# A change to a kernel

A Trainium2 kernel in raw Bass. Each change is traced through the code before it is run; then its result is given, and at the end why.

## The inputs

From the reference program:

~~~python
D_MODEL = 1024
BATCH = 1
SEQ = 256
DEPTH = 1
DEC_BATCH = 8
DEC_SEQ = 1
PAST_LEN = 2048
PAGE_SIZE = 128
N_META = 16
D_MIX = 2 * D_MODEL
D_SSM = D_MIX // 2
D_CONF = D_MIX - D_SSM
SSD_HEAD_DIM = 64
SSD_HEADS = D_SSM // SSD_HEAD_DIM
SSD_GROUPS = 2
SSD_STATE = 128
SSD_CONV = 4
SSD_CONV_DIM = D_SSM + 2 * SSD_GROUPS * SSD_STATE
CHUNK = 128
CONF_WIDTH = 31
N_EXPERTS = 32
TOP_K = 4
D_FF = D_MODEL
SWIGLU_LIMIT = 7.0
SWIGLU_ALPHA = 1.702
MOE_BLOCK = 128
EPS = 1e-5
D_IN_PROJ = D_SSM + SSD_CONV_DIM + SSD_HEADS + 2 * D_CONF
kernel_name = 'hymba_ssd_conformer_moe_step'
F32 = jnp.float32
~~~

The reference program's inputs, by name, type and shape:

~~~text
x_prompt: float32 [1, 256, 1024]
x_sample: float32 [8, 1, 1024]
state_ssm: float32 [1, 8, 16, 64, 128]
state_ssd_conv: float32 [1, 8, 3, 1536]
state_conf_conv: float32 [1, 8, 30, 1024]
meta_tokens: float32 [16, 1024]
g_mix: float32 [1, 1024]
w_in: float32 [1, 1024, 4624]
conv_ssd_w: float32 [1, 4, 1536]
conv_ssd_b: float32 [1, 1536]
dt_bias: float32 [1, 16]
a_log: float32 [1, 16]
d_skip: float32 [1, 16]
g_ssd_norm: float32 [1, 1024]
conv_conf_w: float32 [1, 31, 1024]
conv_conf_b: float32 [1, 1024]
ln_conf_g: float32 [1, 1024]
ln_conf_b: float32 [1, 1024]
w_out: float32 [1, 2048, 1024]
g_ffn: float32 [1, 1024]
w_router: float32 [1, 1024, 32]
b_router: float32 [1, 32]
w_gate: float32 [1, 32, 1024, 1024]
b_gate: float32 [1, 32, 1024]
w_up: float32 [1, 32, 1024, 1024]
b_up: float32 [1, 32, 1024]
w_down: float32 [1, 32, 1024, 1024]
b_down: float32 [1, 32, 1024]
g_final: float32 [1024]
~~~

## The kernel

This version passes the check below. Parts that the changes do not touch are left out, as marked.

~~~python
from contextlib import ExitStack
import concourse.bass as bass
from concourse import mybir
from concourse.alu_op_type import AluOpType as ALU
F32 = mybir.dt.float32
I32 = mybir.dt.int32
U32 = mybir.dt.uint32
ACT = mybir.ActivationFunctionType
AX = mybir.AxisListType.X
P = 128
D = 1024
KT = D // P
META, SEQ, NB = 16, 256, 8
TP = META + SEQ
T = TP + NB
TN = SEQ + NB
HEADS, HD, NST, GROUPS = 16, 64, 128, 2
HPG = HEADS // GROUPS
XBC = D + 2 * GROUPS * NST
XT_ = XBC // P
CW, SW = 31, 4
NE, TOPK = 32, 4
CAP = 128
HALF = 64
QUAR, NSMALL = 32, 16
OVER = (TN * TOPK) // (CAP + 1) + NSMALL
EPS = 1e-5
LIMIT, ALPHA = 7.0, 1.702
FAR = 4096.0
COL_Z, COL_X, COL_DT, COL_VAL, COL_GATE = 0, D, D + XBC, D + XBC + HEADS, 2 * D + XBC + HEADS
X_TILE, Z_TILE, TILES = 2 * KT, 2 * KT + XT_, 3 * KT + XT_
NCH = TILES // 4
TILE_COLS = ([c + P * m for m in range(KT) for c in (COL_VAL, COL_GATE)] + [COL_X + P * m for m in range(XT_)]
             + [COL_Z + P * m for m in range(KT)])
VEC_PARTS = (("gmx", KT), ("gxb", XT_), ("gsn", KT), ("gcb", KT), ("glg", KT), ("glb", KT), ("gff", KT), ("gxw", SW * XT_),
             ("cw", KT * CW), ("wdt", KT * HEADS), ("wr", KT * NE), ("brt", NE), ("dtb", HEADS), ("aneg", HEADS), ("dsk", KT))
VEC_AT, VECS = {}, 0
# ... lines 38 to 40 left out
def build(nc, I, O):
    ctx = ExitStack()
    with ctx:
        def sb(name, n, dt=F32):
            return ctx.enter_context(nc.sbuf_tensor(name, [P, n], dt))
        def sem(name):
            return ctx.enter_context(nc.semaphore(name))
        def view(t, off, *dims):
            n = 1
            for d in dims:
                n *= d
            a = t[:, off:off + n]
            if len(dims) == 1:
                return a
            names = "abc"[:len(dims)]
            return a.rearrange("p (" + " ".join(names) + ") -> p " + " ".join(names),
                               **dict(zip(names, dims)))
        def flat(ap):
            names = " ".join("abcd"[:len(ap.shape) - 1])
            return ap.rearrange(f"p {names} -> p ({names})")
        def bc(ap, axis, n):
            a = ap.unsqueeze(axis)
            s = list(a.shape)
            s[axis] = n
            return a.to_broadcast(s)
        PIECE = 2 * D
        NP = 12
# ... lines 68 to 71 left out
        ps = ctx.enter_context(nc.psum_tensor("ps", [P, 8, 512], F32))
        PAD = CW - 1 - META
# ... lines 74 to 95 left out
        NST_IN = 4
# ... lines 97 to 99 left out
        def sm(*dims):
            n = 1
            for d in dims:
                n *= d
            v = view(small, so[0], *dims)
            so[0] += n
            return v
        ident, tri, tri_s, ones, mean_w = sm(P), sm(P), sm(P), sm(P), sm(P)
        vecs = sm(VECS)
        def vec(name, *dims):
            a = vecs[:, VEC_AT[name][0]:VEC_AT[name][1]]
            if not dims:
                return a
            names = "ab"[:len(dims)]
            return a.rearrange("p (" + " ".join(names) + ") -> p " + " ".join(names), **dict(zip(names, dims)))
        gmx, gxb, gsn, gcb, glg, glb, gff = (vec(n) for n in ("gmx", "gxb", "gsn", "gcb", "glg", "glb", "gff"))
        xw, cw = vec("gxw", SW, XT_), vec("cw", KT, CW)
# ... lines 117 to 135 left out
        xg, ys = view(extra, 4096, D), view(extra, 5120, D)
        xT, hT_e = view(extra, 6144, D), view(extra, 7168, D)
        brow = view(acts, 0, D)
        oh = view(acts, D, HALF)
# ... lines 140 to 149 left out
        SG = view(acts, D + 256, TN)
        S = view(acts, 9872, 3, CAP)
# ... lines 152 to 170 left out
        hsq = view(acts, 7792 + 1024, D)
        names = ("consts x_lo x_hi vec_loaded sq_a sq_v stat_mm xr_ready uT_ready win_done gsig_ready glu_done csmp_loaded xsmp_loaded "
                 "dt_mm dt_v dt_exp dt_ready ctap_ready conv_done xtap_ready xtail_out xconv_done xs_pre xa_ready z_out "
                 "acum_mm meta_v meta_exp decb_ready xtok_mm xdt_ready cb_mm acb_mm d_ready e_ready ce_ready m_ready xdec_ready "
                 "y_mm st_mm y_ready hT_ready hT_out kept_out mean_mm cent_ready csq_ready var_mm lr_ready norm_ready conf_ready "
                 "xs_tr dtx_ready dtx_out sh_new sh_y sy_ready yg_ready ysq_ready yvar_mm yr_ready yn_ready "
                 "wo_y_landed wo_conf_landed wo_used wo_mm acc_ready h_tr hsq_ready hr_v hstd_ready xn_ready lg_mm nm_ready topexp "
                 "gates_ready pos_mm cnt_ready ht_done ht_ready xt_done xt_ready xg_out oh_ready "
                 "rows_zeroed rows_loaded late_loaded xg_done sg_tr pick_done gp_ready sc_done gate_done g_ready hdn_ready "
                 "y_back p_ready acc_done s_ready rank_ready sg_ready sort_mm order_ready o_list sig_ready gate_used piece_used o_tab f_ready f_out f_rd iota_ready").split()
        ev = {n: sem(n) for n in names}
        landed = [sem(f"pair_landed{i}") for i in range(NP // 2)]
        win_landed = [sem(f"win_landed{i}") for i in range(5)]
        st_in = [sem(f"state_landed{s}") for s in range(NST_IN)]
        spread_in = [sem(f"spread_landed{s}") for s in range(NST_IN)]
        sh_out = [sem(f"state_out{s}") for s in range(NST_IN)]
        block = ctx.enter_context(nc.Block())
        WIN_BUF = (0, 1, 2, 3, 4, 0, 1, 2, 3)
        WIN_PLACE = ((extra, 0), (extra, 4096), (ring, 16384), (ring, 20480), (ring, 12288))
        def win(c):
            t, o = WIN_PLACE[WIN_BUF[c]]
            return view(t, o, KT, 512)
        def win_row(c):
            t, o = WIN_PLACE[WIN_BUF[c]]
            return view(t, o, KT * 512)
        def tile_bank(j):
            return 3 * (j % 2) if j >= Z_TILE else j % 6
        def wout(q):
            return view(ring if q < 4 else extra, (16384 if q < 4 else 0) + (q % 4) * PIECE, 2, D)
        def wout_row(q):
            return view(ring if q < 4 else extra, (16384 if q < 4 else 0) + (q % 4) * PIECE, PIECE)
        def piece(p):
            return view(ring, p * PIECE, 2, D)
        def pair_row(q):
            return view(ring, 2 * q * PIECE, 2 * PIECE)
        dtx_d = nc.dram_tensor("dtx_rows", (NB, D), F32, kind="Internal").ap()
        expert_w = I["w_experts"]
        def expert_pair(e, q):
            return expert_w[bass.ds(e, 1), q].rearrange("o p n -> p (o n)")
        tok = [(0, P), (P, P), (2 * P, NB)]
        NR = CW - 1
        CONV_SETS = ((0, 1), (2, 3), (4, 5, 6, 7))
        ROUNDS = NR * len(CONV_SETS)
        UNIT_R = ((71, 72, 74, 75), (75, 76, 78, 79), (79, 80, 82, 83), (83, 84, 86, 87))
        UNIT_Z = (2, 4, 5, 7, 8)
        @block.sync
        def _(sp):
            for h, e_ in enumerate(("x_lo", "x_hi")):
                sp.dma_start(flat(xT_in[:, 4 * h:4 * h + 4, :]), I["x_cm"][:, 4 * T * h:4 * T * (h + 1)]).then_inc(ev[e_], 16)
            def load_win(c):
                sp.dma_start(win_row(c), I["w_in_t"][c]).then_inc(win_landed[WIN_BUF[c]], 16)
            def load_wout(q, landed_):
                sp.dma_start(wout_row(q), I["w_out_t"][q]).then_inc(landed_, 16)
            def prefetch(q):
                sp.dma_start(pair_row(q), expert_pair(0, q)).then_inc(landed[q], 16)
            def load_state(b):
                sp.dma_start(flat(state[b % NST_IN]), I["state_t"][b]).then_inc(st_in[b % NST_IN], 16)
# ... lines 228 to 251 left out
            def spread(b):
                sp.dma_start(flat(dtxb[b % NST_IN]), dtx_d[b].partition_broadcast(P)).then_inc(spread_in[b % NST_IN], 16)
# ... lines 254 to 284 left out
            sp.dma_start(brow[96:96 + NE, :], I["b_up"]).then_inc(ev["rows_loaded"], 16)
            sp.wait_ge(ev["wo_used"], 1)
            for q in range(4):
                sp.dma_start(ys[QUAR * q:QUAR * q + NE, 0:256], I["b_down"][:, 256 * q:256 * (q + 1)]
                             ).then_inc(ev["y_back"], 16)
            sp.dma_start(gfin, I["g_final"].partition_broadcast(P)).then_inc(ev["late_loaded"], 16)
            sp.wait_ge(ev["order_ready"], 1)
            with sp.Fori(0, NE - 1) as i:
                e = sp.value_load(order[0:1, bass.ds(i + 2, 1)], min_val=0, max_val=NE - 1)
                sp.wait_ge(ev["gate_used"], i + 1)
                for q in range(2):
                    sp.dma_start(pair_row(q), expert_pair(e, q)).then_inc(landed[q], 16)
                for q in range(2, NP // 2):
                    sp.wait_ge(ev["piece_used"], i * 8 + 2 * q - 2)
                    sp.dma_start(pair_row(q), expert_pair(e, q)).then_inc(landed[q], 16)
            sp.wait_ge(ev["o_tab"], 1)
            n_over = sp.value_load(otab[0:1, OVER:OVER + 1], min_val=0, max_val=OVER)
            with sp.If(n_over > 0):
                sp.wait_ge(ev["o_list"], 1)
                with sp.Fori(0, OVER) as j:
                    with sp.If(j < n_over):
                        e = sp.value_load(otab[0:1, bass.ds(j, 1)], min_val=0, max_val=NE - 1)
                        sp.wait_ge(ev["piece_used"], j * 8 + NE * 8)
                        for q in range(NP // 2):
                            sp.dma_start(pair_row(q), expert_pair(e, q)).then_inc(landed[q], 16)
            sp.wait_ge(ev["f_ready"], 3)
            sp.dma_start(O["y_p"][0, 0:P], hout[:, 0, :]).then_inc(ev["f_out"], 16)
            sp.dma_start(O["y_p"][0, P:2 * P], hout[:, 1, :]).then_inc(ev["f_out"], 16)
            sp.dma_start(O["y_s"].rearrange("b o d -> (b o) d"), hout[0:NB, 2, :]).then_inc(ev["f_out"], 16)
            sp.wait_ge(ev["f_out"], 48)
            sp.wait_ge(ev["hT_out"], 16)
            sp.wait_ge(ev["kept_out"], 64)
        @block.gpsimd
        def _(g):
# ... lines 319 to 331 left out
            nc.gpsimd.iota(iota_f, [[1, P]], base=0, channel_multiplier=0,
                           allow_small_or_imprecise_dtypes=True).then_inc(ev["iota_ready"], 1)
            g.wait_ge(ev["yvar_mm"], 1)
            g.drain()
# ... lines 336 to 351 left out
        def _(a):
# ... lines 353 to 363 left out
            def gate_out(m):
                a.wait_ge(ev["win_done"], 2 * m + 2)
                if m >= 2:
                    a.wait_ge(ev["glu_done"], m - 1)
                act(sgt[:, m % 2, :], ps[:, tile_bank(2 * m + 1), 0:T], ACT.Sigmoid).then_inc(ev["gsig_ready"], 1)
            def first_wide_tap(m):
                a.wait_ge(ev["glu_done"], m + 1)
                act(conv[:, m, 0:SEQ], cbuf[:, m, 0:SEQ], ACT.Identity, scale=cw[:, m, 0:1], bias=gcb[:, m:m + 1]
                    ).then_inc(ev["ctap_ready"], 1)
# ... lines 373 to 389 left out
            def narrow_first(x):
                b_ = tile_bank(X_TILE + x)
                a.wait_ge(ev["win_done"], X_TILE + x + 1)
                act(xtail[:, x, :], ps[:, b_, TP - (SW - 1):T], ACT.Copy)
                if x == 0:
                    a.wait_ge(ev["xsmp_loaded"], 16)
                act(xsmp[:, x, :, SW - 1], ps[:, b_, TP:T], ACT.Copy).then_inc(ev["xtail_out"], 1)
                act(xa[:, x, 0:TP], ps[:, b_, 0:TP], ACT.Identity, scale=xw[:, SW - 1, x:x + 1], bias=gxb[:, x:x + 1]
                    ).then_inc(ev["xtap_ready"], 1)
            def narrow_silu(x):
                a.wait_ge(ev["xconv_done"], x + 1)
                act(xa[:, x, 0:TP], xa[:, x, 0:TP], ACT.Silu).then_inc(ev["xa_ready"], 1)
# ... lines 402 to 413 left out
            def z_tiles(first, last):
                for z in range(first, last):
                    a.wait_ge(ev["win_done"], Z_TILE + z + 1)
                    act(zT[:, z, :], ps[:, tile_bank(Z_TILE + z), 0:TN], ACT.Silu).then_inc(ev["z_out"], 1)
# ... lines 418 to 468 left out
            act(stat[:, 3, 0:3], stat[:, 0, 0:3], ACT.Copy).then_inc(ev["topexp"], 1)
            def inputs_out(i2, b):
                a.wait_ge(ev["xg_done"], i2 + 1 + b)
                act(xg[:, 512 * b:512 * (b + 1)], ps[:, 4 + b, :], ACT.Copy).then_inc(ev["xg_out"], 1)
            def sigmoid(i2):
                for b in range(2):
                    a.wait_ge(ev["g_ready"], i2 + 1 + b)
                    act(sig[:, 512 * b:512 * (b + 1)], ge[:, 512 * b:512 * (b + 1)], ACT.Sigmoid, scale=ALPHA
                        ).then_inc(ev["sig_ready"], 1)
            def hidden_out(i2, b):
                a.wait_ge(ev["ht_done"], i2 + 1 + b)
                act(hT_e[:, 512 * b:512 * (b + 1)], ps[:, b, :], ACT.Copy).then_inc(ev["ht_ready"], 1)
            def output_out(n):
                a.wait_ge(ev["piece_used"], n * 8 + 8)
                for b in range(2):
                    act(ys[:, 512 * b:512 * (b + 1)], ps[:, 4 + b, :], ACT.Copy).then_inc(ev["y_back"], 1)
            def inputs_out_s(i2):
                a.wait_ge(ev["xg_done"], i2 + 2)
                act(xg[:, 0:256], ps[:, 4, 0:256], ACT.Copy).then_inc(ev["xg_out"], 2)
            def sigmoid_s(i2):
                a.wait_ge(ev["g_ready"], i2 + 2)
                act(sig[:, 0:256], ge[:, 0:256], ACT.Sigmoid, scale=ALPHA).then_inc(ev["sig_ready"], 2)
            def hidden_out_s(i2):
                a.wait_ge(ev["ht_done"], i2 + 2)
                act(hT_e[:, 0:256], ps[:, 0, 0:256], ACT.Copy).then_inc(ev["ht_ready"], 2)
            def output_out_s(n):
                a.wait_ge(ev["piece_used"], n * 8 + 8)
                act(ys[:, 0:256], ps[:, 4, 0:256], ACT.Copy).then_inc(ev["y_back"], 2)
            def gates_out(n):
                a.wait_ge(ev["pick_done"], n + 1)
                act(gp, ps[:, 7, 0:TN], ACT.Copy).then_inc(ev["gp_ready"], 1)
            inputs_out(0, 0)
            inputs_out(0, 1)
            with a.Fori(0, NE // 2) as ii:
# ... lines 503 to 514 left out
                output_out_s(small_)
            a.wait_ge(ev["o_tab"], 1)
            n_over = a.value_load(otab[0:1, OVER:OVER + 1], min_val=0, max_val=OVER)
            with a.If(n_over > 0):
# ... lines 519 to 536 left out
        def _(v):
            V = nc.vector
            TT, TS, STT = V.tensor_tensor, V.tensor_scalar, V.scalar_tensor_tensor
# ... lines 540 to 548 left out
            def wide_conv(first, last):
                for q in range(first, last):
                    tiles, k = CONV_SETS[q // NR], 1 + q % NR
                    if k == 1:
                        v.wait_ge(ev["ctap_ready"], tiles[-1] + 1)
                    for m in tiles:
                        STT(conv[:, m, 0:SEQ], cbuf[:, m, k:k + SEQ], cw[:, m, k:k + 1], conv[:, m, 0:SEQ], ALU.mult, ALU.add)
                    v.drain()
            def glu(m):
                if m == 0:
                    v.wait_ge(ev["csmp_loaded"], 16)
                    v.wait_ge(ev["consts"], 1)
                v.wait_ge(ev["gsig_ready"], m + 1)
                val = ps[:, tile_bank(2 * m), :]
                TT(cbuf[:, m, PAD:PAD + TP], val[:, 0:TP], sgt[:, m % 2, 0:TP], ALU.mult)
                TT(csmp[:, m, :, CW - 1], val[:, TP:T], sgt[:, m % 2, TP:T], ALU.mult).then_inc(ev["glu_done"], 1)
# ... lines 565 to 654 left out
            def rows_of_chunk(n, r, g_):
                v.wait_ge(ev["xtok_mm"], n + 1)
                for h in range(2):
                    TT(xdt[0:r, 8 * h:8 * h + 8, :], ps[0:r, 1 + h, :].rearrange("p (h d) -> p h d", h=HPG),
                       bc(dtt[0:r, g_, 8 * h:8 * h + 8], 2, HD), ALU.mult)
                V.tensor_copy(flat(btok[0:r]), ps[0:r, 7, 0:256]).then_inc(ev["xdt_ready"], 1)
# ... lines 661 to 710 left out
            def decode(b):
                s = state[b % NST_IN]
                v.wait_ge(st_in[b % NST_IN], 16 * (b // NST_IN + 1))
                TT(s, s, bc(decb[:, b, :], 2, HD), ALU.mult)
                v.drain()
                v.wait_ge(spread_in[b % NST_IN], 16 * (b // NST_IN + 1))
                for g_ in range(GROUPS):
                    half = flat(s[:, 8 * g_:8 * g_ + 8, :])
                    h = STT(half, flat(dtxb[b % NST_IN][:, 8 * g_:8 * g_ + 8, :]), xa[:, KT + g_, TP + b:TP + b + 1], half, ALU.mult, ALU.add)
                h.then_inc(ev["sh_new"], 1)
# ... lines 721 to 772 left out
            for j, (c, r) in enumerate(tok):
                V.tensor_copy(topf[0:r, j, :], topi[0:r, j, 0:TOPK])
            v.wait_ge(ev["iota_ready"], 1)
            v.drain()
            for j, (c, r) in enumerate(tok):
# ... lines 778 to 804 left out
            def choose_slots(src, col, width):
                for j, (c, r) in enumerate(tok):
                    h = TS(S[0:r, j, 0:width], iota_f[0:r, 0:width], src[0:r, j, bass.ds(col, 1)], None, ALU.is_equal)
                return h
            def choose_bias(src, col):
                return V.tensor_copy(oh, src[:, bass.ds(col, 1)].to_broadcast([P, HALF]))
            v.wait_ge(ev["kept_out"], 64)
            choose_slots(slotp, 1, CAP).then_inc(ev["s_ready"], 1)
            v.wait_ge(ev["rows_zeroed"], 1)
            choose_bias(pick, 1).then_inc(ev["oh_ready"], 1)
# ... lines 815 to 844 left out
            v.drain()
            V.memset(zero32, 0.0).then_inc(ev["rank_ready"], 1)
            def take_inputs(i2):
                for b in range(2):
                    v.wait_ge(ev["xt_done"], i2 + 1 + b)
                    TT(xT[:, 512 * b:512 * (b + 1)].rearrange("p (c h s) -> p c h s", c=4, h=2),
                       ps[:, 2 + b, :].rearrange("p (c h s) -> p c h s", c=4, h=2),
                       bc(gff.rearrange("p (h c) -> p c h", h=2), 3, HALF), ALU.mult).then_inc(ev["xt_ready"], 1)
            def take_inputs_s(i2):
                v.wait_ge(ev["xt_done"], i2 + 2)
                TT(xT[:, 0:256].rearrange("p (c q s) -> p c q s", c=2, q=4),
                   ps[:, 2, 0:256].rearrange("p (c q s) -> p c q s", c=2, q=4),
                   bc(gff.rearrange("p (q c) -> p c q", q=4), 3, QUAR), ALU.mult).then_inc(ev["xt_ready"], 2)
            def gate_in_s(n):
                v.wait_ge(ev["gate_done"], n + 1)
                TS(ge[:, 0:256], ps[:, 0, 0:256], LIMIT, None, ALU.min).then_inc(ev["g_ready"], 2)
            def hidden_s(n, i2):
                v.wait_ge(ev["piece_used"], n * 8 + 4)
                u, g_ = ue[:, 0:256], ge[:, 0:256]
                TS(u, ps[:, 2, 0:256], LIMIT, -LIMIT, ALU.min, ALU.max)
                v.drain()
                STT(u, u, 1.0, g_, ALU.add, ALU.mult)
                v.drain()
                v.wait_ge(ev["sig_ready"], i2 + 2)
                TT(hdn[:, 0:256], u, sig[:, 0:256], ALU.mult).then_inc(ev["hdn_ready"], 2)
            def add_back(n):
                for m in range(4):
                    v.wait_ge(ev["sc_done"], n + m + 1)
                    both = accT.rearrange("p (h m) t -> p m h t", h=2)[:, m]
                    TT(both, ps[:, 6:8, 0:TN], both, ALU.add).then_inc(ev["acc_done"], 1)
            def gate_in(n):
                for b in range(2):
                    v.wait_ge(ev[("gate_done", "gate_used")[b]], n + 1)
                    TS(ge[:, 512 * b:512 * (b + 1)], ps[:, b, :], LIMIT, None, ALU.min).then_inc(ev["g_ready"], 1)
            def hidden(n, i2):
                v.wait_ge(ev["piece_used"], n * 8 + 4)
                for b in range(2):
                    u, g_ = ue[:, 512 * b:512 * (b + 1)], ge[:, 512 * b:512 * (b + 1)]
                    TS(u, ps[:, 2 + b, :], LIMIT, -LIMIT, ALU.min, ALU.max)
                    v.drain()
                    STT(u, u, 1.0, g_, ALU.add, ALU.mult)
                    v.drain()
                    v.wait_ge(ev["sig_ready"], i2 + 1 + b)
                    TT(hdn[:, 512 * b:512 * (b + 1)], u, sig[:, 512 * b:512 * (b + 1)], ALU.mult
                       ).then_inc(ev["hdn_ready"], 1)
            v.wait_ge(ev["sg_tr"], 1)
            V.tensor_copy(SG[0:64, :], ps[0:64, 6, 0:TN]).then_inc(ev["sg_ready"], 1)
            V.tensor_copy(Pm[:, 0, :], ps[:, 7, 0:TN]).then_inc(ev["p_ready"], 1)
            take_inputs(0)
            v.wait_ge(ev["sort_mm"], 1)
            V.tensor_copy(order[0:1, 1:NE + 1], ps[0:1, 1, 0:NE])
            V.tensor_copy(cnts[0:1, 1:NE + 1], ps[0:1, 1, NE:2 * NE])
# ... lines 897 to 899 left out
            v.drain()
            V.memset(zero32, 0.0).then_inc(ev["order_ready"], 1)
            TT(ktmp, cntf, capr, ALU.subtract)
            v.drain()
# ... lines 904 to 909 left out
            v.drain()
            V.tensor_copy(otab[:, OVER:OVER + 1], cum[:, NE - 1:NE]).then_inc(ev["o_tab"], 1)
            def gates_of(n, slot, bank):
                return STT(Pm[:, bank, :], ps[:, 6, 0:TN], slot_id[:, slot:slot + 1], gp, ALU.is_equal, ALU.mult)
            with v.Fori(0, NE // 2) as ii:
                big, small_ = ii * 2, ii * 2 + 1
                add_back(big * 4)
                gate_in(big)
                v.wait_ge(ev["xg_done"], big * 2 + 2)
                choose_slots(slotp_s, big + 2, QUAR).then_inc(ev["s_ready"], 1)
                hidden(big, big * 2)
                v.wait_ge(ev["gp_ready"], big + 1)
                gates_of(big, 0, 0)
                gates_of(big, 1, 1).then_inc(ev["p_ready"], 1)
                choose_bias(pick, big + 2).then_inc(ev["oh_ready"], 1)
                take_inputs_s(small_ * 2)
                add_back(small_ * 4)
                gate_in_s(small_)
                v.wait_ge(ev["xg_done"], small_ * 2 + 2)
                choose_slots(slotp_s, small_ + 2, CAP).then_inc(ev["s_ready"], 1)
                hidden_s(small_, small_ * 2)
                v.wait_ge(ev["gp_ready"], small_ + 1)
                gates_of(small_, 2, 0).then_inc(ev["p_ready"], 1)
                choose_bias(pick, small_ + 2).then_inc(ev["oh_ready"], 1)
                take_inputs(small_ * 2 + 2)
            add_back(NE * 4)
            n_over = v.value_load(otab[0:1, OVER:OVER + 1], min_val=0, max_val=OVER)
            with v.If(n_over > 0):
# ... lines 938 to 955 left out
                v.drain()
                V.memset(zero32, 0.0).then_inc(ev["o_list"], 1)
                with v.Fori(0, OVER) as j:
                    with v.If(j < n_over):
# ... lines 960 to 962 left out
                           ALU.subtract)
                        v.drain()
                        for t, (c, r) in enumerate(tok):
                            TS(S[0:r, t, :], iota_f[0:r, :], oslot[0:r, t:t + 1], None, ALU.is_equal)
                        choose_bias(eye4, e)
                        v.drain()
                        V.memset(zero32, 0.0).then_inc(ev["s_ready"], 1)
                        take_inputs(j * 2 + 2 * (NE + 1))
                        gate_in(j + NE)
                        hidden(j + NE, j * 2 + 2 * NE)
                        v.wait_ge(ev["gp_ready"], j + NE + 1)
                        for b in range(2):
                            TS(Pm[:, b, :], ps[:, 6, 0:TN], ob[:, bass.ds(j, 1)], slot_id[:, b:b + 1], ALU.subtract, ALU.is_equal)
                        v.drain()
                        for b in range(2):
                            h = TT(Pm[:, b, :], Pm[:, b, :], gp, ALU.mult)
                        h.then_inc(ev["p_ready"], 1)
                        add_back(j * 4 + 4 * (NE + 1))
            v.drain()
            V.memset(zero32, 0.0).then_inc(ev["f_rd"], 1)
            v.wait_ge(ev["hsq_ready"], 2)
            TS(stat[:, 1, 0:3], stat[:, 0, 0:3], 1.0 / D, EPS, ALU.mult, ALU.add).then_inc(ev["hr_v"], 1)
# ... lines 985 to 988 left out
            for j, (c, r) in enumerate(tok):
                STT(hout[0:r, j, :], ps[0:r, 2 * j:2 * j + 2, :].rearrange("p a b -> p (a b)"), stat[0:r, 1, j:j + 1],
                    gfin[0:r, :], ALU.mult, ALU.mult).then_inc(ev["f_ready"], 1)
        @block.tensor
        def _(pe):
            MM = nc.tensor.matmul
            def TR(out, in_):
                r = in_.shape[0]
                return nc.tensor.transpose(out, in_, ident[0:r, 0:r])
            pe.wait_ge(ev["consts"], 1)
            for m in (0, 4, 1, 5, 2, 6, 3, 7):
# ... lines 1000 to 1002 left out
            def w_in_tiles(first, last):
                for j in range(first, last):
# ... lines 1005 to 1009 left out
                    elif j >= X_TILE + 6:
                        x = j - 6 - X_TILE if j < Z_TILE else (8, 11)[j - Z_TILE]
                        pe.wait_ge(ev["xconv_done"], x + 1)
                    elif j >= 6:
                        pe.wait_ge(ev["glu_done"], (j - 6) // 2 + 1)
                    lo = META if j >= Z_TILE else 0
                    for k in range(KT):
                        if j == 0:
# ... lines 1018 to 1035 left out
            def chunk_rows(n, c, r):
                pe.wait_ge(ev["xa_ready"], XT_)
                if n:
                    pe.wait_ge(ev["xdt_ready"], n)
                if n:
                    pe.wait_ge(ev["hT_ready"], 3 if n == 1 else 5)
                for m in range(KT):
                    TR(ps[0:r, 1 + m // 4, P * (m % 4):P * (m % 4 + 1)], xa[:, m, c:c + r])
                for g_ in range(GROUPS):
                    h = TR(ps[0:r, 7, P * g_:P * (g_ + 1)], xa[:, KT + g_, c:c + r])
                h.then_inc(ev["xtok_mm"], 1)
# ... lines 1047 to 1085 left out
            def sample_y(b):
                pe.wait_ge(ev["sh_new"], b + 1)
                for m in range(KT):
                    h = MM(ps[:, 7, NB * m + b:NB * m + b + 1], state[b % NST_IN][:, 2 * m:2 * m + 2, :].rearrange("p h d -> p (h d)"),
                           xa[:, KT + 2 + m // 4, TP + b:TP + b + 1], start=True, stop=True)
                h.then_inc(ev["sh_y"], 1)
            def conf_tiles(first, last):
                for m in range(first, last):
                    for k in range(KT):
                        if m == 0:
                            pe.wait_ge(ev["conf_ready"], k + 1)
                        h = MM(ps[:, m, 0:TN], wout(4 + k // 2)[:, k % 2, P * m:P * (m + 1)], conv[:, k, :],
                               start=(k == 0), stop=False, skip_group_check=True)
                return h
            pe.wait_ge(ev["xa_ready"], XT_ + 1)
            for m in range(KT):
# ... lines 1102 to 1129 left out
            for m in range(KT):
                for k in range(KT):
                    if m == 0:
                        pe.wait_ge(ev["yn_ready"], k + 1)
                    h = MM(ps[:, m, 0:TN], wout(k // 2)[:, k % 2, P * m:P * (m + 1)], yT[:, k, :],
                           start=False, stop=(k == KT - 1), skip_group_check=True)
                h.then_inc(ev["wo_mm"], 1)
            pe.wait_ge(ev["acc_ready"], 8)
# ... lines 1138 to 1147 left out
            for j, (c, r) in enumerate(tok):
                for i_ in range(j):
                    MM(ps[0:r, 7, NE * j:NE * (j + 1)], ones[:, 0:r], mask[:, i_, :], start=(i_ == 0), stop=False)
                MM(ps[0:r, 7, NE * j:NE * (j + 1)], tri_s[0:r, 0:r], mask[0:r, j, :], start=(j == 0), stop=True)
            for j, (c, r) in enumerate(tok):
                h = MM(ps[:, 7, 96:128], ones[0:r, :], mask[0:r, j, :], start=(j == 0), stop=(j == 2))
            h.then_inc(ev["pos_mm"], 1)
            def halves(bank):
                return [ps[HALF * h:HALF * (h + 1), bank, :] for h in range(2)]
            def gather(n):
                for b in range(n):
                    for j, (c, r) in enumerate(tok):
                        for h_, dst in enumerate(halves(4 + b)):
                            h = MM(dst, S[0:r, j, HALF * b:HALF * (b + 1)], xn[0:r, j, 512 * h_:512 * (h_ + 1)],
                                   start=(j == 0), stop=(j == 2))
                    h.then_inc(ev["xg_done"], 3 - n)
            def turn(n, src, bank, done):
                for b in range(n):
                    for c in range(4):
                        h = TR(ps[:, bank + b, P * c:P * (c + 1)], src[:, 512 * b + P * c:512 * b + P * (c + 1)])
                    h.then_inc(done, 3 - n)
            def bias(bank, row):
                for h_, dst in enumerate(halves(bank)):
                    MM(dst, oh[row:row + NE, :], brow[row:row + NE, 512 * h_:512 * (h_ + 1)],
                       start=True, stop=False, skip_group_check=True)
            def piece_products(p, b, src, bank, fresh, i16):
                pe.wait_ge(landed[p // 2], i16)
                hs = []
                for k in range(2):
                    kk = 2 * (p % 4) + k
                    o = 512 * b + P * (kk % 4) + HALF * (kk // 4)
                    for h_, dst in enumerate(halves(bank + b)):
                        hs.append(MM(dst, src[:, o:o + HALF], piece(p)[:, k, 512 * h_:512 * (h_ + 1)],
                                     start=(fresh and kk == 0), stop=(kk == KT - 1), skip_group_check=True))
                return hs[0], hs[-1]
            def scatter(n, m, n4):
                if m:
                    pe.wait_ge(ev["acc_done"], n4 + m)
                for b in range(n):
                    for h_ in range(2):
                        rows = slice(HALF * h_, HALF * (h_ + 1))
                        h = MM(ps[:, 6 + h_, 0:TN], ys[rows, 512 * b + P * m:512 * b + P * (m + 1)], Pm[rows, b, :],
                               start=(b == 0), stop=(b == n - 1))
                h.then_inc(ev["sc_done"], 1)
            def quarters(bank):
                return [ps[QUAR * q:QUAR * (q + 1), bank, 0:256] for q in range(4)]
            def gather_s():
                for j, (c, r) in enumerate(tok):
                    for q, dst in enumerate(quarters(4)):
                        h = MM(dst, S[0:r, j, 0:QUAR], xn[0:r, j, 256 * q:256 * (q + 1)], start=(j == 0), stop=(j == 2))
                h.then_inc(ev["xg_done"], 2)
            def turn_s(src, bank, done):
                for c in range(2):
                    h = TR(ps[:, bank, P * c:P * (c + 1)], src[:, P * c:P * (c + 1)])
                h.then_inc(done, 2)
            def bias_s(bank, row):
                for q, dst in enumerate(quarters(bank)):
                    MM(dst, oh[row:row + NE, 0:QUAR], brow[row:row + NE, 256 * q:256 * (q + 1)],
                       start=False, stop=False, skip_group_check=True)
            def piece_products_s(p, src, bank, fresh, i16):
                pe.wait_ge(landed[p // 2], i16)
                hs = []
                for k in range(2):
                    kk = 2 * (p % 4) + k
                    o = P * (kk % 2) + QUAR * (kk // 2)
                    for q, dst in enumerate(quarters(bank)):
                        hs.append(MM(dst, src[:, o:o + QUAR], piece(p)[:, k, 256 * q:256 * (q + 1)],
                                     start=(fresh and kk == 0), stop=(kk == KT - 1), skip_group_check=True))
                return hs[0], hs[-1]
            def scatter_s(m, n4):
                if m:
                    pe.wait_ge(ev["acc_done"], n4 + m)
                for h_ in range(2):
                    q = m // 2 + 2 * h_
                    h = MM(ps[:, 6 + h_, 0:TN], ys[QUAR * q:QUAR * (q + 1), P * (m % 2):P * (m % 2 + 1)],
                           Pm[QUAR * q:QUAR * (q + 1), 0, :], start=True, stop=True)
                h.then_inc(ev["sc_done"], 1)
            def pick_slots():
                for row in (0, NE):
                    for h_, dst in enumerate(halves(6 + row // NE)):
                        h = MM(dst[:, 0:TN], oh[row:row + NE, :], SG[row:row + NE, :], start=True, stop=True)
                h.then_inc(ev["pick_done"], 1)
            def by_width(count, what):
                with pe.If(count < HALF + 1):
                    what(1)
                with pe.Else():
                    what(2)
            def count_of(i):
                return pe.value_load(cnts[0:1, bass.ds(i, 1)], min_val=0, max_val=TN)
            pe.wait_ge(ev["cnt_ready"], 1)
            pe.wait_ge(ev["s_ready"], 1)
            pe.wait_ge(ev["xn_ready"], 3)
            first = pe.value_load(cnti[0:1, 1:2], min_val=0, max_val=TN)
# ... lines 1241 to 1248 left out
            by_width(first, lambda n: turn(n, xg, 2, ev["xt_done"]))
            pe.wait_ge(ev["rank_ready"], 1)
            by_place = pick[0:NE, 1:NE + 1]
            MM(ps[0:1, 1, 0:NE], slot_id[0:NE, 2:3], by_place, start=True, stop=True)
            MM(ps[0:1, 1, NE:2 * NE], cntcol[0:NE], by_place, start=True, stop=True)
            MM(ps[:, 1, 5 * NE:6 * NE], ones[0:NE, :], krow2[0:NE, :], start=True, stop=True)
            pe.wait_ge(ev["sg_ready"], 1)
            for j, (c, r) in enumerate(tok):
                h = MM(ps[0:r, 1, NE * (2 + j):NE * (3 + j)], SG[0:NE, c:c + r], by_place, start=True, stop=True)
            h.then_inc(ev["sort_mm"], 1)
            pe.wait_ge(ev["rows_loaded"], 32)
            pe.wait_ge(ev["order_ready"], 1)
            def gate_of(n, i16, then):
                for p in range(4):
                    _, h = piece_products(p, 0, xT, 0, False, i16)
                    if p == 3:
                        h.then_inc(ev["gate_done"], 1)
                    then(n, p)
            def up_of(n, i16):
                if n == 2:
                    bias(1, 64)
                    bias(3, 96)
                    for p in range(4):
                        _, h = piece_products(p, 1, xT, 0, False, i16)
                    h.then_inc(ev["gate_used"], 1)
                for p in range(4, 8):
                    for b in range(n):
                        h0, h = piece_products(p, b, xT, 2, False, i16)
                        if n == 1 and p == 4:
                            h0.then_inc(ev["gate_used"], 1)
                    h.then_inc(ev["piece_used"], 1)
            def turn_hidden(n, i2):
                for b in range(n):
                    pe.wait_ge(ev["hdn_ready"], i2 + 1 + b)
                    for c in range(4):
                        h = TR(ps[:, b, P * c:P * (c + 1)], hdn[:, 512 * b + P * c:512 * b + P * (c + 1)])
                    h.then_inc(ev["ht_done"], 3 - n)
            def down_of(n, i2, i16):
                for p in range(8, NP):
                    for b in range(n):
                        if p == 8:
                            pe.wait_ge(ev["ht_ready"], i2 + 1 + b)
                            pe.wait_ge(ev["xg_out"], i2 + 3 + b)
                        _, h = piece_products(p, b, hT_e, 4, True, i16)
                    h.then_inc(ev["piece_used"], 1)
            def gate_s(i16, then):
                for p in range(4):
                    _, h = piece_products_s(p, xT, 0, True, i16)
                    if p == 0:
                        bias_s(0, 64)
                    if p == 3:
                        h.then_inc(ev["gate_done"], 1)
                    then(p)
            def up_s(i16):
                for p in range(4, 8):
                    h0, h = piece_products_s(p, xT, 2, True, i16)
                    if p == 4:
                        h0.then_inc(ev["gate_used"], 1)
                        bias_s(2, 96)
                    h.then_inc(ev["piece_used"], 1)
            def down_s(i2, i16):
                pe.wait_ge(ev["ht_ready"], i2 + 2)
                pe.wait_ge(ev["xg_out"], i2 + 3)
                for p in range(8, NP):
                    _, h = piece_products_s(p, hT_e, 4, True, i16)
                    h.then_inc(ev["piece_used"], 1)
            def former_ready(i):
                pe.wait_ge(ev["p_ready"], i + 1)
                pe.wait_ge(ev["y_back"], i * 2 + 64)
            def big_expert(i, count):
                pe.wait_ge(ev["oh_ready"], i + 1)
                pe.wait_ge(ev["xt_ready"], i * 2 + 2)
                bias(0, 64)
                bias(2, 96)
                def former_rows(n, p):
                    if p == 0:
                        former_ready(i)
                    scatter_s(p, i * 4)
                gate_of(1, i * 16 + 16, former_rows)
                by_width(count, lambda n: up_of(n, i * 16 + 16))
                pe.wait_ge(ev["s_ready"], i + 2)
                gather_s()
                by_width(count, lambda n: turn_hidden(n, i * 2))
                pe.wait_ge(ev["acc_done"], i * 4 + 4)
                pick_slots()
                pe.wait_ge(ev["xg_out"], i * 2 + 4)
# ... lines 1335 to 1337 left out
            def small_expert(i, former, following):
                pe.wait_ge(ev["oh_ready"], i + 1)
                pe.wait_ge(ev["xt_ready"], i * 2 + 2)
                def former_rows(n, p):
                    if p == 0:
                        former_ready(i)
                    scatter(n, p, i * 4)
                by_width(former, lambda n: gate_s(i * 16 + 16, lambda p: former_rows(n, p)))
                up_s(i * 16 + 16)
                pe.wait_ge(ev["s_ready"], i + 2)
                by_width(following, gather)
                pe.wait_ge(ev["hdn_ready"], i * 2 + 2)
                turn_s(hdn, 0, ev["ht_done"])
                pe.wait_ge(ev["acc_done"], i * 4 + 4)
                pick_slots()
                def turn_following(n):
                    for b in range(n):
                        pe.wait_ge(ev["xg_out"], i * 2 + 3 + b)
                    turn(n, xg, 2, ev["xt_done"])
                by_width(following, turn_following)
                down_s(i * 2, i * 16 + 16)
            with pe.Fori(0, NE // 2) as ii:
                count, following = count_of(ii * 2 + 1), count_of(ii * 2 + 3)
                big_expert(ii * 2, count)
                small_expert(ii * 2 + 1, count, following)
            former_ready(NE)
            for m in range(4):
                scatter_s(m, NE * 4)
            pe.wait_ge(ev["o_tab"], 1)
            n_over = pe.value_load(otab[0:1, OVER:OVER + 1], min_val=0, max_val=OVER)
            with pe.If(n_over > 0):
                with pe.Fori(0, OVER) as j:
                    with pe.If(j < n_over):
                        pe.wait_ge(ev["s_ready"], j + NE + 2)
                        gather(2)
                        pe.wait_ge(ev["xg_out"], j * 2 + 2 * (NE + 2))
                        turn(2, xg, 2, ev["xt_done"])
                        pe.wait_ge(ev["xt_ready"], j * 2 + 2 * (NE + 2))
                        bias(0, 64)
                        bias(2, 96)
                        gate_of(2, j * 16 + 16 * (NE + 1), lambda n, p: None)
                        up_of(2, j * 16 + 16 * (NE + 1))
                        turn_hidden(2, j * 2 + 2 * NE)
                        pe.wait_ge(ev["acc_done"], j * 4 + 4 * (NE + 1))
                        pick_slots()
                        down_of(2, j * 2 + 2 * NE, j * 16 + 16 * (NE + 1))
                        pe.wait_ge(ev["p_ready"], j + NE + 2)
                        pe.wait_ge(ev["y_back"], j * 2 + NE * 2 + 66)
                        for m in range(4):
                            scatter(2, m, j * 4 + 4 * (NE + 1))
            pe.wait_ge(ev["f_rd"], 1)
            for j, (c, r) in enumerate(tok):
                for m in range(KT):
                    h = TR(ps[0:r, 2 * j + m // 4, P * (m % 4):P * (m % 4 + 1)], accT[:, m, c:c + r])
                h.then_inc(ev["h_tr"], 1)
_INS = ["x_cm", "vecs", "w_in_t", "w_out_t", "csmp_in", "xsmp_in", "state_t", "b_gate", "b_up", "b_down", "g_final", "w_experts"]
_OUTS = {"y_p": (1, SEQ, D), "y_s": (NB, 1, D), "ssm_p_t": (P, D), "ssd_p_t": (P, XT_ * (SW - 1 + NB)),
         "conf_p_t": (P, KT, CW - 1), "ssm_s_t": (NB, P, D), "ssd_s_t": (P, XT_ * NB * SW), "conf_s_t": (P, KT * NB * CW)}
def _channels(a):
    a = a.reshape(a.shape[:-1] + (a.shape[-1] // P, P))
    return a.transpose((a.ndim - 1, a.ndim - 2) + tuple(range(a.ndim - 2)))
def kernel(**inputs):
    import numpy as _np
    import concourse.bacc as _bacc
    from concourse import mybir as _mybir
    from concourse.bass_utils import run_bass_kernel_spmd as _run
    nc = _bacc.Bacc("TRN2", target_bir_lowering=False, num_devices=1)
    arrays, ins, outs = {}, {}, {}
    x = {n: _np.asarray(a) for n, a in inputs.items()}
# ... lines 1407 to 1427 left out
    for name in _INS:
        a = _np.ascontiguousarray(laid[name])
        arrays[f"in_{name}"] = a
        ins[name] = nc.dram_tensor(f"in_{name}", a.shape, _mybir.dt.from_np(a.dtype), kind="ExternalInput").ap()
    for name, shape in _OUTS.items():
        outs[name] = nc.dram_tensor(f"out_{name}", shape, F32, kind="ExternalOutput").ap()
# ... lines 1434 to 1442 left out
    conf_s = got["conf_s_t"].reshape(P, KT, NB, CW)[..., 1:].transpose(2, 3, 1, 0).reshape(1, NB, CW - 1, D)
    return tuple(_np.ascontiguousarray(a) for a in (y_p, y_s, ssm_p, ssd_p, conf_p, ssm_s, ssd_s, conf_s))
~~~

## The check

Each version is built for the chip and then run in the instruction-level simulator with its race detector on. The run must end, and the outputs must be finite and agree with the reference within bounds. A version can fail by a data race, a semaphore race, a deadlock, NaN or inf, wrong values, a read of memory that it has not written, or a refusal by the build. The simulator fills memory that was never written with NaN and refuses most reads of bytes that still belong to an earlier tile.

## Change 1, to the kernel above

~~~diff
--- before.py
+++ after.py
@@ -177,7 +177,7 @@
                  "wo_y_landed wo_conf_landed wo_used wo_mm acc_ready h_tr hsq_ready hr_v hstd_ready xn_ready lg_mm nm_ready topexp "
                  "gates_ready pos_mm cnt_ready ht_done ht_ready xt_done xt_ready xg_out oh_ready "
                  "rows_zeroed rows_loaded late_loaded xg_done sg_tr pick_done gp_ready sc_done gate_done g_ready hdn_ready "
-                 "y_back p_ready acc_done s_ready rank_ready sg_ready sort_mm order_ready o_list sig_ready gate_used piece_used o_tab f_ready f_out f_rd iota_ready").split()
+                 "y_back p_ready acc_done s_ready rank_ready sg_ready sort_mm order_ready o_list sig_ready gate_used gate_half up_first piece_used o_tab f_ready f_out f_rd iota_ready").split()
         ev = {n: sem(n) for n in names}
         landed = [sem(f"pair_landed{i}") for i in range(NP // 2)]
         win_landed = [sem(f"win_landed{i}") for i in range(5)]
@@ -291,8 +291,8 @@
             sp.wait_ge(ev["order_ready"], 1)
             with sp.Fori(0, NE - 1) as i:
                 e = sp.value_load(order[0:1, bass.ds(i + 2, 1)], min_val=0, max_val=NE - 1)
-                sp.wait_ge(ev["gate_used"], i + 1)
                 for q in range(2):
+                    sp.wait_ge(ev[("gate_half", "gate_used")[q]], i + 1)
                     sp.dma_start(pair_row(q), expert_pair(e, q)).then_inc(landed[q], 16)
                 for q in range(2, NP // 2):
                     sp.wait_ge(ev["piece_used"], i * 8 + 2 * q - 2)
@@ -859,7 +859,7 @@
                 v.wait_ge(ev["gate_done"], n + 1)
                 TS(ge[:, 0:256], ps[:, 0, 0:256], LIMIT, None, ALU.min).then_inc(ev["g_ready"], 2)
             def hidden_s(n, i2):
-                v.wait_ge(ev["piece_used"], n * 8 + 4)
+                v.wait_ge(ev["up_first"], n + 1)
                 u, g_ = ue[:, 0:256], ge[:, 0:256]
                 TS(u, ps[:, 2, 0:256], LIMIT, -LIMIT, ALU.min, ALU.max)
                 v.drain()
@@ -877,8 +877,11 @@
                     v.wait_ge(ev[("gate_done", "gate_used")[b]], n + 1)
                     TS(ge[:, 512 * b:512 * (b + 1)], ps[:, b, :], LIMIT, None, ALU.min).then_inc(ev["g_ready"], 1)
             def hidden(n, i2):
-                v.wait_ge(ev["piece_used"], n * 8 + 4)
                 for b in range(2):
+                    if b == 0:
+                        v.wait_ge(ev["up_first"], n + 1)
+                    else:
+                        v.wait_ge(ev["piece_used"], n * 8 + 4)
                     u, g_ = ue[:, 512 * b:512 * (b + 1)], ge[:, 512 * b:512 * (b + 1)]
                     TS(u, ps[:, 2 + b, :], LIMIT, -LIMIT, ALU.min, ALU.max)
                     v.drain()
@@ -1179,7 +1182,7 @@
                     for h_, dst in enumerate(halves(bank + b)):
                         hs.append(MM(dst, src[:, o:o + HALF], piece(p)[:, k, 512 * h_:512 * (h_ + 1)],
                                      start=(fresh and kk == 0), stop=(kk == KT - 1), skip_group_check=True))
-                return hs[0], hs[-1]
+                return hs
             def scatter(n, m, n4):
                 if m:
                     pe.wait_ge(ev["acc_done"], n4 + m)
@@ -1213,7 +1216,7 @@
                     for q, dst in enumerate(quarters(bank)):
                         hs.append(MM(dst, src[:, o:o + QUAR], piece(p)[:, k, 256 * q:256 * (q + 1)],
                                      start=(fresh and kk == 0), stop=(kk == KT - 1), skip_group_check=True))
-                return hs[0], hs[-1]
+                return hs
             def scatter_s(m, n4):
                 if m:
                     pe.wait_ge(ev["acc_done"], n4 + m)
@@ -1260,23 +1263,33 @@
             pe.wait_ge(ev["order_ready"], 1)
             def gate_of(n, i16, then):
                 for p in range(4):
-                    _, h = piece_products(p, 0, xT, 0, False, i16)
+                    hs = piece_products(p, 0, xT, 0, False, i16)
                     if p == 3:
-                        h.then_inc(ev["gate_done"], 1)
+                        hs[-1].then_inc(ev["gate_done"], 1)
                     then(n, p)
             def up_of(n, i16):
-                if n == 2:
+                if n == 1:
+                    for p in range(4, 8):
+                        hs = piece_products(p, 0, xT, 2, False, i16)
+                        if p == 4:
+                            hs[0].then_inc(ev["gate_half"], 1)
+                            hs[1].then_inc(ev["gate_used"], 1)
+                        if p == 7:
+                            hs[-2].then_inc(ev["up_first"], 1)
+                        hs[-1].then_inc(ev["piece_used"], 1)
+                else:
                     bias(1, 64)
                     bias(3, 96)
                     for p in range(4):
-                        _, h = piece_products(p, 1, xT, 0, False, i16)
-                    h.then_inc(ev["gate_used"], 1)
-                for p in range(4, 8):
-                    for b in range(n):
-                        h0, h = piece_products(p, b, xT, 2, False, i16)
-                        if n == 1 and p == 4:
-                            h0.then_inc(ev["gate_used"], 1)
-                    h.then_inc(ev["piece_used"], 1)
+                        hs = piece_products(p, 1, xT, 0, False, i16)
+                        if p % 2:
+                            hs[-1].then_inc(ev[("gate_half", "gate_used")[p // 2]], 1)
+                    for p in range(4, 8):
+                        hs = piece_products(p, 0, xT, 2, False, i16)
+                    hs[-1].then_inc(ev["up_first"], 1)
+                    for p in range(4, 8):
+                        hs = piece_products(p, 1, xT, 2, False, i16)
+                        hs[-1].then_inc(ev["piece_used"], 1)
             def turn_hidden(n, i2):
                 for b in range(n):
                     pe.wait_ge(ev["hdn_ready"], i2 + 1 + b)
@@ -1289,29 +1302,33 @@
                         if p == 8:
                             pe.wait_ge(ev["ht_ready"], i2 + 1 + b)
                             pe.wait_ge(ev["xg_out"], i2 + 3 + b)
-                        _, h = piece_products(p, b, hT_e, 4, True, i16)
-                    h.then_inc(ev["piece_used"], 1)
+                        hs = piece_products(p, b, hT_e, 4, True, i16)
+                    hs[-1].then_inc(ev["piece_used"], 1)
             def gate_s(i16, then):
                 for p in range(4):
-                    _, h = piece_products_s(p, xT, 0, True, i16)
+                    hs = piece_products_s(p, xT, 0, True, i16)
                     if p == 0:
                         bias_s(0, 64)
+                    if p == 1:
+                        hs[-1].then_inc(ev["gate_half"], 1)
                     if p == 3:
-                        h.then_inc(ev["gate_done"], 1)
+                        hs[-1].then_inc(ev["gate_done"], 1)
                     then(p)
             def up_s(i16):
                 for p in range(4, 8):
-                    h0, h = piece_products_s(p, xT, 2, True, i16)
+                    hs = piece_products_s(p, xT, 2, True, i16)
                     if p == 4:
-                        h0.then_inc(ev["gate_used"], 1)
+                        hs[0].then_inc(ev["gate_used"], 1)
                         bias_s(2, 96)
-                    h.then_inc(ev["piece_used"], 1)
+                    if p == 7:
+                        hs[-2].then_inc(ev["up_first"], 1)
+                    hs[-1].then_inc(ev["piece_used"], 1)
             def down_s(i2, i16):
                 pe.wait_ge(ev["ht_ready"], i2 + 2)
                 pe.wait_ge(ev["xg_out"], i2 + 3)
                 for p in range(8, NP):
-                    _, h = piece_products_s(p, hT_e, 4, True, i16)
-                    h.then_inc(ev["piece_used"], 1)
+                    hs = piece_products_s(p, hT_e, 4, True, i16)
+                    hs[-1].then_inc(ev["piece_used"], 1)
             def former_ready(i):
                 pe.wait_ge(ev["p_ready"], i + 1)
                 pe.wait_ge(ev["y_back"], i * 2 + 64)
~~~

### Trace

1. The hunks, in order.
 - Names: semaphores `gate_half` and `up_first` are added.
 - Sync queue: in the expert loop, pair 0 is reloaded after `gate_half`, pair 1 after `gate_used`. Buffer: `ring`, pieces 0-3.
 - `hidden_s`: the wait changes from `piece_used` n*8+4 to `up_first` n+1. It reads PSUM bank 2.
 - `hidden`: b=0 waits on `up_first`, b=1 on `piece_used`. It reads banks 2 and 3.
 - `piece_products`, `piece_products_s`: they return the whole list of matmuls.
 - `gate_of`, `up_of`, `down_of`: use the lists. `up_of(1)` puts `gate_half`, `gate_used` and `up_first` on chosen matmuls. `up_of(2)` does all of bank 2 before bank 3.
 - `gate_s`, `up_s`, `down_s`: `gate_half` after p=1, `up_first` on `hs[-2]` at p=7.

2. Are the new counts one per expert? On the wide path, `up_of(1)` gives `gate_half` +1 and `gate_used` +1 at p=4. `up_of(2)` gives `gate_half` at p=1 and `gate_used` at p=3, through `[p // 2]` with p odd. On the narrow path, `gate_s` gives `gate_half` at p=1 in either `by_width` branch, and `up_s` gives `gate_used`. `up_first` is one each in `up_of(1)`, `up_of(2)` and `up_s`. Expert 0 brings all three to 1, expert 15 to 16, expert 31 to 32. The vector wait `n + 1` matches. An overflow round j calls `up_of(2, ...)`, making `up_first` j+33, against `hidden(j + NE, ...)` waiting for j+NE+1 = j+33. Counts agree.

3. Can pair 0 be overwritten while its pieces 0 and 1 are still being read? On the sync queue, i=0 waits `gate_half` >= 1.
 - `up_of(1)`: the increment sits on the first matmul of p=4. Pieces 0-3 were read only by `gate_of`, earlier on the tensor queue. The Trainium skill's tensor engine page states that matmuls start and complete in program order, so those reads are over.
 - `up_of(2)`: p=1's last matmul follows the b=0 pass in `gate_of` and both b=1 pieces of pair 0.
 - `gate_s`: the last matmul of p=1 ends pieces 0 and 1 for the narrow expert, which has no second pass.
 Pair 1 waits for `gate_used`, after p=3 in each form. At the last trip, i=30, the wait is 31, met by expert 30. The reload is ordered.

4. Pairs 2 to 5: the wait is `i * 8 + 2 * q - 2`, so q=2 needs 2 and q=3 needs 4 for i=0. In `up_of(2)`, `piece_used` now counts only the b=1 pass over pieces 4-7. At value 2, pieces 4 and 5 have been read by both passes, since the b=0 pass lies wholly before it. Pieces 8-11 keep one increment each in `down_of` and `down_s`, making 8 per expert. These reloads close too.

5. Does `up_of(2)` let the vector engine read bank 2 while bank 3 is written? The b=0 loop ends with `hs[-1].then_inc(ev["up_first"], 1)`, after every bank 2 product. The next loop passes b=1, so it writes bank 3. `hidden` at b=0 reads `ps[:, 2 + b, :]`, bank 2 alone. At b=1 it waits for `piece_used` n*8+4, whose fourth increment is the last bank 3 matmul. `bias(3, 96)` precedes both loops. The wide path with n=2 is sound.

6. Is `up_first` equally late in `up_of(1)`? `piece_products` appends, for k=0 then k=1, one matmul per entry of `halves(bank + b)`. The list for p=7 is:
 - `hs[0]`: k=0, partitions 0-63
 - `hs[1]`: k=0, partitions 64-127
 - `hs[2]`: k=1, partitions 0-63
 - `hs[3]`: k=1, partitions 64-127
 `hs[-2].then_inc(ev["up_first"], 1)` is on `hs[2]`; `hs[3]`, kk=7 into `ps[64:128, 2, :]`, carries `piece_used`. When `up_first` rises, only the matmuls through `hs[2]` have completed. Order on the tensor queue says that `hs[3]` ends after `hs[2]`, which gives no cover.

7. What does the vector engine then touch? `hidden` at b=0: `TS(u, ps[:, 2 + b, :], LIMIT, -LIMIT, ALU.min, ALU.max)` reads all 128 partitions of bank 2, including 64-127, which `hs[3]` may still be writing. Does another earlier vector wait cover `hs[3]`? For big=0 the queue holds:
 - `add_back(0)`, waiting `sc_done` up to 4, from scatters inside `gate_of`, before the up products;
 - `gate_in(0)`, waiting `gate_done` and `gate_used`, the latter now on `hs[1]` of p=4;
 - `xg_done` >= 2, which the starting `gather` meets.
 None comes from `hs[3]` or later. The `piece_used` wait, which would cover it, now runs only at b=1, after the b=0 read. Nothing orders the pair.

8. Does the narrow expert repeat it? `piece_products_s` makes eight matmuls per piece: k=0 for q=0-3, then k=1 for q=0-3. At p=7 `hs[-2]` is k=1, q=2 (partitions 64-95), and `hs[-1]` is k=1, q=3, writing `ps[96:128, 2, 0:256]`. `hidden_s` waits `up_first` n+1 and reads `ps[:, 2, 0:256]`, all four quarters. For n=1 its earlier vector waits are `sc_done` up to 8 from `gate_s`, `gate_done` 2, and `xg_done` 4 from the former `gather_s`; all precede `up_s`. `hidden_s` no longer waits on `piece_used` at all. The narrow path runs for every odd expert, whatever the counts, so the unordered pair does not hang on how tokens are routed.

9. What kind of fault is it? The last matmul accumulates into a bank and quadrant that the vector engine reads. The Trainium skill's PSUM page says such access by two engines is not arbitrated and must be guarded by semaphore per bank and quadrant. Lateness of the vector engine might hide a wrong value, but supplies no order. A race check would report it even then.

10. Remaining places. Is `hdn` overwritten too soon at b=0? `turn_hidden` or `turn_s` of the former expert precedes the new `up_first` on the tensor queue, so its reads are complete. `down_of` and `down_s` keep `piece_used` on the same last matmul. No new cycle of waits appears: `up_first` needs only products already waiting on `landed`. The omitted parts of `big_expert` and `small_expert` follow the calls in question; none can add a wait inside `hidden_s` between `up_first` and its read.

11. Weighing: the counts, the reloads and the n=2 reordering hold. The fault is `up_first` placed one matmul early, in `up_of(1)` and in `up_s`. The second is met at expert 1 on every schedule; the first may come earlier, at expert 0, if its count is at most 64. Wrong values are possible but depend on timing, while the missing order is certain. The forecast is a data race on PSUM bank 2 between the last up matmul and the clamp on the vector engine.

Verdict before the run: it fails with a data race (chance of passing: 4 in 100).

### Result

The version failed with a data race.

~~~text
PsumBankConflict: PSUM bank conflict (core 0): DVE READ(ps) and the earlier PE WRITE(ps) both use PSUM bank 2, partitions 64-95, and nothing orders them: the earlier instruction is PE instruction #828 and engine DVE is only synchronized with PE instructions through #827.
Prior Instruction I-2964 :  PE Matmult out=[dt.float32@ps_set+263168:[[4096, 64], [1, 512]]] in=[dt.float32@ring_set+15872:[[24576, 128], [1, 512]], dt.float32@extra_set+6592:[[8192, 128], [1, 64]]] start_tensor_calc=False stop_tensor_calc=True tile_size=(128, 64) tile_position=(0, 64)  update:S[piece_used]++1
Current Instruction I-1602 : DVE TensorScalarPtr wait:S[up_first]>=R[DVE_tmp_1569] out=[dt.float32@extra_set+2048:[[8192, 128], [1, 512]]] in=[dt.float32@ps_set+1024:[[4096, 128], [1, 512]], 7, -7] op0=AluOpType.min reverse0=False op1=AluOpType.max reverse1=False apply_transpose=False is_tensor_scalar_addr=False is_scalar_tensor_tensor=False is_tensor_tensor_scan=False negate_second_output=False 
~~~

## Trying a fix

Step 6 found it: PE #828, I-2964, is `hs[3]`, carrying `piece_used`; I-1602, the clamp in `hidden`, waits `up_first`, reaching only #827, `hs[2]`. Partitions 64-95 of bank 2 are the reported overlap. Step 8's narrow twin needs mending too. Each read needs a later increment.

~~~diff
--- before.py
+++ after.py
@@ -860,5 +860,5 @@
                 TS(ge[:, 0:256], ps[:, 0, 0:256], LIMIT, None, ALU.min).then_inc(ev["g_ready"], 2)
             def hidden_s(n, i2):
-                v.wait_ge(ev["up_first"], n + 1)
+                v.wait_ge(ev["piece_used"], n * 8 + 4)
                 u, g_ = ue[:, 0:256], ge[:, 0:256]
                 TS(u, ps[:, 2, 0:256], LIMIT, -LIMIT, ALU.min, ALU.max)
@@ -1275,7 +1275,7 @@
                             hs[0].then_inc(ev["gate_half"], 1)
                             hs[1].then_inc(ev["gate_used"], 1)
-                        if p == 7:
-                            hs[-2].then_inc(ev["up_first"], 1)
                         hs[-1].then_inc(ev["piece_used"], 1)
+                    MM(halves(3)[0], oh[96:96 + NE, :], brow[96:96 + NE, 0:512],
+                       start=True, stop=True, skip_group_check=True).then_inc(ev["up_first"], 1)
                 else:
                     bias(1, 64)
~~~

`up_first` now rides a matmul after `hs[3]`; it writes half of bank 3, whose value is unused at n=1. `xt_ready` orders it after the older bank 3 reads, and `up_first` precedes the next read and the `oh` rewrite. `hidden_s` waits for the true last product; `up_s` still counts `up_first` for later experts. Counts stay one per expert. The risk is a rule on the extra matmul or a second race that the first hid; passing is likely. Chance of passing: 87 in 100.

The patched version passed the check.

The run confirms that the patched order has no race which the check reports; the patched version was not run on a chip. The patch cures both pairs: the wide read now follows a matmul after `hs[-1]`, and `hidden_s` waits for the last product. It gives up the narrow wait on `up_first` and adds a matmul whose result is unused. `up_s` still marks `hs[-2]`, now only a count. Neither hunk was tested alone.

## Why change 1 failed

The deciding rule, in the Trainium skill's PSUM page: two engines on one bank and quadrant need a semaphore order. Before the change, the `piece_used` wait for n\*8+4 gave it, since its fourth increment is the last product at p=7. The page measures an overlapping write and read as `PSUM_COLLISION` with wrong data, so a run on a chip could end with that error and wrong data; it was not run on one.

The trace in hindsight. The forecast of a data race was right, and steps 6 and 7 decided it. The recounts agree: 33+j for an overflow round, `sc_done` 4 and 8, `xg_done` 2 and 4, `piece_used` 2 for pair 2. Step 10 speaks of omitted parts of `small_expert`, but that function is printed whole; this does not bear on the fault.

The result confirms the wide pair. Step 8's narrow pair was not reached by the message; by the code it stands in the failing version, and the patched version closes it with the `piece_used` wait. Which expert triggered the message is not printed; the wait value sits in a register. Step 7's remark on the starting `gather` rested on left-out lines, without affecting the finding.

To carry over. When a wait is moved to a new semaphore, check that its increment, or one counted by an earlier wait on the same engine, sits on or after the last matmul writing any bank and quadrant that the waiting instruction reads, since one bank may be filled by several matmuls to different partitions.
